# A change to a kernel

A Trainium2 kernel in raw Bass. Each change is traced through the code before it is run; then its result is given, and at the end why.

## The inputs

From the reference program:

~~~python
D_MODEL = 1024
BATCH = 1
SEQ = 256
DEPTH = 2
HGRN_HEADS = 8
HGRN_EXPAND = 128
HGRN_VDIM = 128
HGRN_KEY_WIDTH = HGRN_HEADS * HGRN_EXPAND
HGRN_VAL_WIDTH = HGRN_HEADS * HGRN_VDIM
HGRN_SCALE = HGRN_EXPAND ** -0.5
CHUNK = 64
F_MIN = 1e-6
CONV_CH = D_MODEL
CONV_K = 3
D_FF = 2816
N_EXPERTS = 8
TOP_K = 2
EPS = 1e-6
N_DENSE = (DEPTH + 1) // 2
N_MOE = DEPTH // 2
IN_SPLITS = (HGRN_KEY_WIDTH, HGRN_KEY_WIDTH, HGRN_VAL_WIDTH, HGRN_VAL_WIDTH,
             CONV_CH, CONV_CH, CONV_CH, D_MODEL, D_MODEL)
IN_WIDTH = sum(IN_SPLITS)
N_BRANCH = 4
BRANCH_W = 256
GM_GROUPS = 4
GM_CHUNK = 128
GM_GD = BRANCH_W // GM_GROUPS
POOL_WINDOWS = (2, 4, 8, 16)
POOL_GD = BRANCH_W // len(POOL_WINDOWS)
ATT_HEADS = 4
ATT_HD = BRANCH_W // ATT_HEADS
IDX_HEADS = 4
IDX_HD = 32
TOPK_MAX = 256
Q_BLOCK = 128
REL_BUCKETS = 32
REL_MAX_DIST = 128
CONV_K_2 = 31
IN_COLS = 2 * BRANCH_W + 4 * BRANCH_W + IDX_HEADS * IDX_HD + IDX_HD + IDX_HEADS + 2 * BRANCH_W + N_BRANCH * D_MODEL
def setup_inputs(seed=0):
    out = dict(first_inputs(seed))
    for name, value in second_inputs(seed + 1).items():
        if name != "x":
            out[name + "_2"] = value
    return out
def setup_inputs(seed=0):
    import zlib
    import numpy as np
    out = dict(_drawn_inputs(seed))
    spreads = {}
    factors = {'lower_bounds': 2.685, 'gm_v_g_2': 3.052, 'conv_ln_b_2': 4.691, 'conv_b_2': 3.182}
    for name, (base, spread) in spreads.items():
        noise = np.random.default_rng([zlib.crc32(name.encode()), seed]).standard_normal(out[name].shape)
        drawn = base * np.exp(spread * noise) if base else spread * noise
        out[name] = __import__('jax').numpy.asarray(drawn.astype(out[name].dtype))
    for name, factor in factors.items():
        out[name] = (out[name] * factor).astype(out[name].dtype)
    return out
~~~

## The kernel

This version passes the check below. Parts that the changes do not touch are left out, as marked.

~~~python
from contextlib import ExitStack, contextmanager
import numpy as np
import concourse.bass as bass
from concourse import mybir
F32 = mybir.dt.float32
F32R = mybir.dt.float32r
U8 = mybir.dt.uint8
I32 = mybir.dt.int32
ALU = mybir.AluOpType
ACT = mybir.ActivationFunctionType
AX = mybir.AxisListType.X
P = 128
S = 256
NT = S // P
D = 1024
KT = D // P
FF = 2816
FT = FF // P
NE = 8
# ... lines 20 to 25 left out
BW = 256
REST = 164
TOPK = 64
REL_BUCKETS = 32
SLAB = 2048
HALF = SLAB // 2
RING = 3
RAW = 6
LEAD = 2
# ... lines 35 to 49 left out
class Tiles:
# ... lines 51 to 53 left out
        self.made, self.count, self.events, self.known = {}, {}, {}, known
# ... lines 55 to 59 left out
    def up(self, name, event=None, n=1):
        s = self.prefix + name
        self.count[s] = self.count.get(s, 0) + n
        if event:
            self.events[event] = (s, self.count[s])
        return self.sem(s), n
    def at(self, event):
        s, v = self.known.get(event, (None, 1)) if self.known is not None else ("first_pass", 1)
        assert s, event
        return self.sem(s), v
# ... lines 70 to 72 left out
    def of(self, name):
        return self.sem(self.prefix + name)
# ... lines 75 to 93 left out
        self.XH = self.sb("XH", [P, KT, S], F32R)
        self.XL = self.sb("XL", [P, KT, S], F32R)
# ... lines 96 to 120 left out
        self.X = self.sb("X", [P, NT, D])
# ... lines 122 to 147 left out
        self.ident = self.sb("ident", [P, P])
# ... lines 149 to 152 left out
        self.ps = self.stack.enter_context(self.nc.psum_tensor("ps", [P, 8, CW], F32))
# ... lines 154 to 167 left out
        at = (SQ if n % 2 == 0 else SF) * SEG
        return self.Z[:, at:at + 2 * CW].rearrange("p (i c) -> p i c", i=2)
    def head(self, s, h):
        at = s * SEG + (h // 4) * (NT * CW) + (h % 4) * P
# ... lines 172 to 178 left out
        at = S - P * t
        return self.skew[h, at:at + P * (2 * S - 1)].rearrange("(p l) -> p l", p=P)[:, 0:S]
class Engine:
# ... lines 182 to 184 left out
        self.early, self.owed, self.finish = 0, 0, None
    def slot(self):
        return (self.n + self.shift) % RING
# ... lines 188 to 190 left out
    def again(self):
        kept = self.n
        self.n, self.shift, self.limit = 0, MOE_BASE, NE * FF_SLABS + LEAD
        with self.k.aside("again_"):
            yield
        self.n, self.shift, self.limit = kept, 0, N_SLABS
def first_groups(l):
# ... lines 198 to 206 stand in the diff
def probs(k):
    return k.XN[:].rearrange("p t d -> p (t d)").rearrange("p (s h q) -> p s h q", s=2, h=4)
def flat(v):
    return v.rearrange("p a b -> p (a b)")
class Sync(Engine):
    def slabs(self, upto, base=0):
        sp, k = self.eng, self.k
        while self.n < upto:
            slot = self.place_of()
            if self.n >= RAW:
                sp.wait_ge(k.of("pe_slab"), self.n - RAW + 1)
            for h in range(2):
                part = slice(h * HALF, (h + 1) * HALF)
                sp.dma_start(k.raw[:, slot, part], k.a["W"][base + self.n, :, part]).then_inc(k.of(f"land{slot}{h}"), 16)
            self.n += 1
    def program(self):
        sp, k = self.eng, self.k
        for t in range(NT):
# ... lines 225 to 230 stand in the diff
        with sp.If(more > 0):
            sp.wait_ge(*k.at("x.end_pe"))
            sp.wait_ge(*k.at("x.end_dve"))
            with self.again():
                self.slabs(self.limit, MOE_BASE)
            sp.wait_ge(*k.at("x2.end_dve"))
        self.slabs(N_SLABS)
        for t in range(NT):
            sp.wait_ge(*k.at(f"g21p.out{t}1"))
            sp.dma_start(k.out[t * P:(t + 1) * P, :], k.X[:, t, :]).then_inc(*k.up("d_out", "stored", 16))
        sp.wait_ge(*k.at("stored"))
class Scalar(Engine):
    def hi(self, count=1):
        act, k = self.eng, self.k
        for _ in range(count):
            if self.n == self.limit:
                return
            slot, at = self.slot(), self.place_of()
            if self.n >= RING:
                act.wait_ge(k.of("pe_slab"), self.n - RING + 1)
            for h in range(2):
                part = slice(h * HALF, (h + 1) * HALF)
                act.wait_ge(k.of(f"land{at}{h}"), 16 * (self.n // RAW + 1))
                act.activation(k.whi[:, slot, part], k.raw[:, at, part], ACT.Copy).then_inc(*k.up("act_hi"))
            self.n += 1
    def turned(self, tag, gain, n=KT, at=0, bank0=0, into=None):
        act, k = self.eng, self.k
        for b in range(n // 2):
            bank, j = k.ps[:, bank0 + b, :], at + 2 * b
            act.wait_ge(*k.at(f"{tag}.tp{b}"))
            if gain is None:
                act.activation((into or k.XH)[:, j:j + 2, :], bank.rearrange("p (a b) -> p a b", a=2), ACT.Copy).then_inc(*k.up("act_split", f"{tag}{b}.h"))
                continue
            act.activation(k.XH[:, j, :], bank[:, 0:S], ACT.Copy, scale=gain(2 * b))
# ... lines 265 to 289 stand in the diff
        act.wait_ge(*k.now("act_step"))
        act.activation(k.rsin, k.ss, ACT.Sqrt, scale=1.0 / D, bias=k.eps).then_inc(*k.up("act_step", f"{tag}.rms"))
    def hi_pair(self):
        self.hi(2 - self.early)
        self.early = 0
    def first_group(self, l, n):
        act, k = self.eng, self.k
        T, (s, g) = f"m{l}.", first_groups(l)[n]
# ... lines 298 to 301 left out
        if s == SF:
# ... lines 303 to 310 left out
            act.activation(KN[:, g, 1], src[:, 1], ACT.Sigmoid, scale=k.nrs[:, 1:2]).then_inc(*k.up("act_evac", first_event(l, s, g)))
# ... lines 312 to 314 left out
        act.activation(to[:, 1], src[:, 1], func, scale=k.rsin[:, 1:2]).then_inc(*k.up("act_evac", first_event(l, s, g)))
    def late_group(self, T, it, j):
        act, k = self.eng, self.k
        n = 3 * it + j
        bank = 2 * (n % 2)
# ... lines 320 to 322 left out
        act.activation(to[:, 1], src[:, 1], ACT.Copy, scale=k.rsin[:, 1:2]).then_inc(*k.up("act_evac", f"{T}ev{j}.{it}"))
    def head_inputs(self, T, it):
        act, k = self.eng, self.k
        for b in range(2):
# ... lines 327 to 332 left out
            act.activation(k.LFH[:, b], k.head(SF, 2 * it + b), ACT.Copy).then_inc(*k.up("act_split", f"{T}lfh{b}.{it}"))
# ... lines 334 to 336 left out
            act.activation(stage[:, 0, 2:4, :], k.head(SQ, 2 * it + b), ACT.Copy, scale=HGRN_SCALE).then_inc(*k.up("act_split", f"{T}qs{b}.{it}"))
    def head_turned(self, T, it):
        act, k = self.eng, self.k
        for b in range(2):
            act.wait_ge(*k.at(f"{T}tq{b}.{it}"))
            act.activation(k.KQ[:, b], k.ps[:, 4 + b, :], ACT.Copy).then_inc(*k.up("act_evac", f"{T}kq{b}.{it}"))
# ... lines 343 to 366 left out
    def conv_turned(self, T, n, bank):
# ... lines 368 to 371 left out
        act.activation(k.conv_in(n), k.ps[:, bank:bank + 2, :], ACT.Copy).then_inc(*k.up("act_evac", f"{T}c{n}.in"))
    def conv_split(self, T, g):
        act, k = self.eng, self.k
        act.wait_ge(*k.at(f"{T}c{2 * g + 1}.y"))
        act.activation(k.CVH[:, 4 * g:4 * g + 4, :], k.conv_out()[:, 4 * g:4 * g + 4, :], ACT.Copy).then_inc(*k.up("act_split", f"{T}cv{g}.h"))
    def mixer1(self, l):
        act, k = self.eng, self.k
        T = f"m{l}."
# ... lines 380 to 382 left out
        for n in range(6):
            self.hi_pair()
            self.first_group(l, n)
            if n == 0:
                act.wait_ge(*k.at(T + "lbs"))
                act.wait_ge(*k.at(T + "n.rms"))
                act.activation(flat(k.XN[:]), flat(k.ps[:, 4:8, :]), ACT.Copy).then_inc(*k.up("act_split", T + "lbd"))
# ... lines 390 to 416 left out
        act.activation(k.orn, k.oss, ACT.Sqrt, scale=1.0 / P, bias=k.eps).then_inc(*k.up("act_step", T + "orms"))
        act.wait_ge(*k.at(T + "ev1.2"))
        act.activation(k.seg(SGO), k.seg(SGO), ACT.Silu).then_inc(*k.up("act_step", T + "g"))
        self.hi()
        act.wait_ge(*k.at(T + "ev2.3"))
        act.activation(k.seg(SGB), k.seg(SGB), ACT.Sigmoid).then_inc(*k.up("act_step", T + "gb"))
        self.hi()
        gw = k.pcols[:, l * LCOLS + 16:l * LCOLS + 17]
        self.turned(T + "o", lambda i: gw, bank0=4)
        self.hi()
        act.wait_ge(*k.at(T + "ev0.3"))
        act.activation(k.seg(SGA), k.seg(SGA), ACT.Sigmoid).then_inc(*k.up("act_step", T + "ga"))
        self.hi(2)
# ... lines 430 to 436 stand in the diff
        act.wait_ge(*k.at(f"{T}.mm{g}"))
        if norm:
            src = k.ps[:, 2 * r:2 * r + NT, :]
            if g == 0:
                act.wait_ge(*k.at(f"{norm}.rs"))
            act.activation(k.SG[:, r, 0], src[:, 0, 0:S], ACT.Silu, scale=k.rsin[:, 0:1])
            act.activation(k.SG[:, r, 1], src[:, 1, 0:S], ACT.Silu, scale=k.rsin[:, 1:2]).then_inc(*k.up("act_gate", f"{T}.sg{g}"))
        else:
            act.activation(k.SG_[:, r:r + 1], k.ps[:, r:r + 1, 0:S], ACT.Silu).then_inc(*k.up("act_gate", f"{T}.sg{g}"))
    def turn(self, T, g, tiles):
        act, k = self.eng, self.k
        act.wait_ge(*k.at(f"{T}.tp{g}"))
        GH, src = (k.GH, k.ps[:, 6:8, 0:S]) if tiles == NT else (k.GH_, k.ps[:, 3, 0:S].rearrange("p (a b) -> p a b", a=2))
        act.activation(GH[:, 2 * g:2 * g + 2, :], src, ACT.Copy).then_inc(*k.up("act_split", f"{T}.gh{g}"))
    def up(self, T, tiles, norm=None, after_first=None):
        for g in range(FF_GROUPS):
            self.hi_pair()
            if g:
                self.turn(T, g - 1, tiles)
            self.gate(T, g, tiles, norm)
            if g < NT and after_first:
                after_first(g)
    def down(self, T, tiles, between=None):
# ... lines 460 to 472 left out
    def gathered(self, T, e, c):
        act, k = self.eng, self.k
        if c % 4 == 3:
            b = c // 4
            act.wait_ge(*k.at(f"{T}.ga{e}.{c}"))
            act.activation(k.XEH[:, 4 * b:4 * b + 4, :], k.ps[:, 6 + b, :].rearrange("p (a b) -> p a b", a=4), ACT.Copy).then_inc(*k.up("act_split", f"{T}.xh{e}.{b}"))
    def place(self, T, e, j):
        act, k = self.eng, self.k
        U = f"{T}.e{e}"
        if j == 1:
# ... lines 483 to 487 left out
            act.activation(k.gslot, k.ps[:, 3, S:S + 1], ACT.Copy).then_inc(*k.up("act_step", f"{U}.pt"))
        elif 1 < j < 2 + KT and e + 1 < NE:
            self.gathered(T, e + 1, j - 2)
    def distances(self, g):
# ... lines 492 to 495 left out
        act.activation(k.RB[:].rearrange("p t h l -> p (t h l)").rearrange("p (h l) -> p h l", h=4), k.ps[:, 4:8, :], ACT.Copy).then_inc(*k.up("act_step", "distc"))
    def experts(self, T):
# ... lines 498 to 500 left out
        for e in range(NE):
            U = f"{T}.e{e}"
# ... lines 503 to 505 left out
            act.activation(k.YH[:], flat(k.ps[:, 4:6, :]), ACT.Copy, scale=k.gslot).then_inc(*k.up("act_split", f"{U}.yh"))
    def moe(self):
# ... lines 508 to 515 left out
        with act.If(more > 0):
            act.wait_ge(*k.at("x.end_pe"))
            act.wait_ge(*k.at("x.end_dve"))
            with self.again():
                self.hi(LEAD)
                self.experts("x2")
# ... lines 522 to 529 stand in the diff
    def post(self, T, t, ready, src, junk):
        act, k = self.eng, self.k
        if t == 0:
            self.root_table()
        act.wait_ge(*k.at(f"{ready}{t}"))
        act.activation(junk, src(t), ACT.Square, accum_out=k.ss[:, t:t + 1]).then_inc(*k.up("act_step", f"{T}.ss{t}"))
        act.wait_ge(*k.now("act_step"))
        act.activation(k.rs[:, t:t + 1], k.ss[:, t:t + 1], ACT.Sqrt, scale=1.0 / D, bias=k.eps).then_inc(*k.up("act_step", f"{T}.rms{t}"))
# ... lines 538 to 542 left out
        self.finish = lambda t: self.post(T + "p", t, T + ".down", lambda t: flat(k.ps[:, 4 * t:4 * t + 2, :]), junk)
        self.down(T, NT)
    def wide_group(self, T, n):
        act, k = self.eng, self.k
        g, src = ORDER2[n], k.ps[:, 2 * (n % 2):2 * (n % 2) + NT, :]
        Z = k.Z2[:].rearrange("p (n t c) -> p n t c", t=NT, c=CW)
# ... lines 549 to 567 left out
    def mixer2(self, l):
        act, k = self.eng, self.k
        T = f"x{l}m."
        ps, pc, sm, rs = k.ps, k.pc2, k.small, k.rsin
        HP, CA, CB, QT, KTT, QI = k.HP, k.CA, k.CB, k.QT, k.KTT, k.QI
        Z = k.Z2[:].rearrange("p (n t c) -> p n t c", t=NT, c=CW)
        V = Z[:, 0, :, BW:]
# ... lines 575 to 583 left out
        self.early = 0
# ... lines 585 to 606 left out
        act.activation(HP[:, :, 30:], ps[:, 4, :].rearrange("p (c t) -> p c t", c=2), ACT.Copy).then_inc(*k.up("act_evac", T + "hp"))
# ... lines 608 to 611 left out
        act.activation(KTT[:], ps[:, 7, :].rearrange("p (c t) -> p c t", c=2), ACT.Copy).then_inc(*k.up("act_evac", T + "tc"))
# ... lines 613 to 615 left out
        act.activation(CB[:, 0, :], ps[:, 5, 0:S], ACT.Sqrt, scale=1.0 / BW, bias=k.eps).then_inc(*k.up("act_step", T + "sd"))
# ... lines 617 to 619 left out
        act.activation(vr, ss, ACT.Sqrt, scale=1.0 / BW, bias=k.eps).then_inc(*k.up("act_step", T + "vr"))
        act.wait_ge(*k.at(T + "ln"))
        for c in range(2):
            act.activation(CA[:, c, :], CA[:, c, :], ACT.Silu, scale=pc[:, 88 + c:89 + c], bias=pc[:, 90 + c:91 + c]).then_inc(*k.up("act_step", T + "conv"))
# ... lines 624 to 629 left out
        act.activation(CB[:], ps[:, 5, :].rearrange("p (c t) -> p c t", c=2), ACT.Copy).then_inc(*k.up("act_evac", T + "gout"))
# ... lines 631 to 635 left out
        act.activation(DT, ps[0:64, 5, :].rearrange("p (a b) -> p a b", a=2), ACT.Copy).then_inc(*k.up("act_evac", T + "dt0"))
# ... lines 637 to 639 left out
        act.activation(DT, ps[0:64, 5, :].rearrange("p (a b) -> p a b", a=2), ACT.Copy).then_inc(*k.up("act_evac", T + "dt1"))
# ... lines 641 to 643 left out
        for c in range(2):
            act.activation(HP[:, c, 0:S], ps[:, 7, c * S:(c + 1) * S], ACT.Copy, scale=pc[:, 96 + c:97 + c]).then_inc(*k.up("act_evac", T + "plout"))
# ... lines 646 to 649 left out
        act.activation(QT[:], ps[:, 6, :].rearrange("p (c t) -> p c t", c=2), ACT.Copy).then_inc(*k.up("act_evac", T + "aout"))
        for n, (done, src) in enumerate(((T + "conv", CA[:]), (T + "gout", CB[:]), (T + "plout", HP[:, :, 0:S]), (T + "aout", QT[:]))):
# ... lines 652 to 654 left out
            act.activation(k.XH[:, 2 * n:2 * n + 2, :], src, ACT.Copy).then_inc(*k.up("act_split", f"{T}xh{n}"))
        self.hi(4)
        self.turned(T + "y", None)
        self.hi(3)
        self.finish = lambda t: self.post(T + "p", t, T + "mm1.", lambda t: flat(ps[:, 4 + 2 * t:6 + 2 * t, :]), k.Z2[:, 0:D])
        self.finish(0)
        self.hi()
# ... lines 662 to 668 stand in the diff
        self.moe()
        for l in range(2):
            if l:
                act.wait_ge(*k.at("pc2n"))
# ... lines 673 to 675 left out
        self.finish(1)
class Vector(Engine):
    def lo(self, count=1):
        dve, k = self.eng, self.k
        for _ in range(count):
            if self.n == self.limit:
                return
            slot, at = self.slot(), self.place_of()
            for h in range(2):
                part = slice(h * HALF, (h + 1) * HALF)
                dve.wait_ge(k.of("act_hi"), 2 * self.n + h + 1)
                dve.tensor_tensor(k.wlo[:, at, part], k.raw[:, at, part], k.whi[:, slot, part], ALU.subtract).then_inc(*k.up("dve_lo"))
            self.n += 1
# ... lines 689 to 691 left out
    def turned(self, tag, gain, n=KT, at=0, bank0=0, into=None):
        dve, k = self.eng, self.k
        XH, XL = into or (k.XH, k.XL)
        for b in range(n // 2):
            bank, j = k.ps[:, bank0 + b, :], at + 2 * b
            dve.wait_ge(*k.at(f"{tag}{b}.h"))
            if gain is None:
                dve.tensor_tensor(XL[:, j:j + 2, :], bank.rearrange("p (a b) -> p a b", a=2), XH[:, j:j + 2, :], ALU.subtract).then_inc(*k.up("dve_split", f"{tag}{b}.l"))
                continue
            dve.scalar_tensor_tensor(out=k.XL[:, j, :], in0=bank[:, 0:S], scalar=gain(2 * b), in1=k.XH[:, j, :], op0=ALU.mult, op1=ALU.subtract)
            dve.scalar_tensor_tensor(out=k.XL[:, j + 1, :], in0=bank[:, S:], scalar=gain(2 * b + 1), in1=k.XH[:, j + 1, :], op0=ALU.mult,
# ... lines 703 to 725 stand in the diff
        self.rest_tiles(tag, gain)
        dve.wait_ge(*k.at(f"{tag}.rms"))
        dve.reciprocal(k.rsin, k.rsin).then_inc(*k.up("dve_step", f"{tag}.rs"))
    def add(self, T, t, ready, src):
        dve, k = self.eng, self.k
        dve.wait_ge(*k.at(f"{ready}{t}"))
        for h in range(2):
            x = k.X[:, t, h * CW:(h + 1) * CW]
            dve.tensor_tensor(x, src(t)[:, h, :], x, ALU.add).then_inc(*k.up("dve_x", f"{T}{t}{h}"))
    def lower_bounds(self, T, l):
        dve, k = self.eng, self.k
        a, e, s, lb = k.lb_a, k.lb_e, k.lb_s, k.lb
        both = s.rearrange("p (o c) -> p o c", o=1).broadcast_to([P, 2, KT])
        diag = k.E1[:].rearrange("p t l c -> p (t l) c")
        self.step(dve.tensor_tensor(s, a[:, 0], a[:, 1], ALU.max))
        dve.tensor_tensor(e, a, both, ALU.subtract).then_inc(*k.up("dve_step", T + "lbe"))
# ... lines 742 to 751 left out
        if l == 0:
            dve.wait_ge(*k.at("ident"))
# ... lines 754 to 767 left out
    def head_rest(self, T, it):
        dve, k = self.eng, self.k
        for b in range(2):
            dve.wait_ge(*k.at(f"{T}lfh{b}.{it}"))
            dve.tensor_tensor(k.LFL[:, b], k.head(SF, 2 * it + b), k.LFH[:, b], ALU.subtract).then_inc(*k.up("dve_split", f"{T}lfl{b}.{it}"))
    def decay(self, T, it, b):
# ... lines 774 to 776 left out
        for i in range(8):
            if i == 7:
                for t in range(NT):
                    x = dve.tensor_tensor(E[:, t, 7, :], E[:, t, 7, :], KQ[:, b, t * S + t * P:t * S + (t + 1) * P], ALU.mult)
                x.then_inc(*k.up("dve_gate", f"{T}x{b}.{it}"))
# ... lines 782 to 803 left out
    def conv_gate(self, T, g):
        dve, k = self.eng, self.k
        dve.wait_ge(*k.at(f"{T}ev1.{g}"))
        B = k.seg(SCB)[:, g]
        dve.tensor_tensor(B, B, k.seg(SCU)[:, g], ALU.mult).then_inc(*k.up("dve_gate", f"{T}bu{g}"))
# ... lines 809 to 822 left out
        dve.tensor_tensor(CV[:, 2 * n:2 * n + 2, :], CV[:, 2 * n:2 * n + 2, :], k.conv_in(n)[:, :, S:], ALU.mult).then_inc(*k.up("dve_gate", f"{T}c{n}.y"))
    def conv_rest(self, T, g):
        dve, k = self.eng, self.k
        at = slice(4 * g, 4 * g + 4)
        dve.wait_ge(*k.at(f"{T}cv{g}.h"))
        dve.tensor_tensor(k.CVL[:, at, :], k.conv_out()[:, at, :], k.CVH[:, at, :], ALU.subtract).then_inc(*k.up("dve_split", f"{T}cv{2 * g + 1}.l"))
    def mixer1(self, l):
        dve, k = self.eng, self.k
        T = f"m{l}."
        c0, ps, pc = l * LCOLS, k.ps, k.pcols
# ... lines 833 to 891 left out
            dve.tensor_tensor(YA[:, j], YA[:, j], YB[:, j], ALU.add).then_inc(*k.up("dve_gate", f"{T}merged{j}"))
# ... lines 893 to 898 left out
        self.owed = 1
        self.finish = lambda t: self.add(T + "out", t, T + "w2.mm", lambda t: ps[:, t:t + 3:2, :])
# ... lines 901 to 911 left out
    def turn(self, T, g, tiles):
# ... lines 913 to 915 left out
        dve.tensor_tensor(GL[:, 2 * g:2 * g + 2, :], src, GH[:, 2 * g:2 * g + 2, :], ALU.subtract).then_inc(*k.up("dve_split", f"{T}.gl{g}"))
    def up(self, T, tiles, norm=None, after_first=None):
        for g in range(FF_GROUPS):
            self.lo(2)
            if g:
                self.turn(T, g - 1, tiles)
            self.gate(T, g, tiles, norm)
            if g < NT and after_first:
                after_first(g)
    def down(self, T, tiles, between=None):
# ... lines 926 to 939 left out
        self.finish = lambda t: self.add("f0.out", t, "f0.down", lambda t: k.ps[:, 4 * t:4 * t + 2, :])
    def slots(self, T, e, POS):
# ... lines 942 to 944 left out
        x.then_inc(*k.up("dve_gate", f"{T}.pm{e}"))
    def gathered(self, T, e, c):
        dve, k = self.eng, self.k
        if c % 4 == 3:
            b = c // 4
            dve.wait_ge(*k.at(f"{T}.xh{e}.{b}"))
            dve.tensor_tensor(k.XEL[:, 4 * b:4 * b + 4, :], k.ps[:, 6 + b, :].rearrange("p (a b) -> p a b", a=4), k.XEH[:, 4 * b:4 * b + 4, :],
                              ALU.subtract).then_inc(*k.up("dve_split", f"{T}.xl{e}"))
    def scatter(self, T, e, t):
        dve, k = self.eng, self.k
        dve.wait_ge(*k.at(f"{T}.sc{e}.{t}"))
        dve.tensor_tensor(k.X[:, t, :], flat(k.ps[:, 4 + 2 * t:6 + 2 * t, :]), k.X[:, t, :], ALU.add).then_inc(*k.up("dve_x", f"{T}.add{e}.{t}"))
# ... lines 957 to 963 left out
    def experts(self, T, POS):
# ... lines 965 to 967 left out
        for c in range(KT):
            self.gathered(T, 0, c)
        for e in range(NE):
            U = f"{T}.e{e}"
            self.up(U, 1, None, (lambda t: self.scatter(T, e - 1, t)) if e else None)
            self.down(U, 1, lambda j: self.place(T, e, j, POS))
            dve.wait_ge(*k.at(f"{U}.yh"))
# ... lines 975 to 980 stand in the diff
        A, TM, RI = k.hot(1), k.mo[:, 292:294], k.small[:, 144:152]
        bc = lambda a: a.rearrange("p (t o) -> p t o", o=1).broadcast_to([P, NT, NE])
        self.step(dve.tensor_reduce(m, src, AX, ALU.max))
        for t in range(NT):
            x = dve.scalar_tensor_tensor(out=A[:, t, :], in0=src[:, t, :], scalar=m[:, t:t + 1], in1=RI, op0=ALU.is_equal, op1=ALU.mult)
        self.step(x)
        self.step(dve.tensor_reduce(TM, A, AX, ALU.max))
        self.step(dve.tensor_tensor(onehot, A, bc(TM), ALU.is_equal))
    def router_tables(self):
# ... lines 990 to 992 left out
        dve.tensor_scalar(k.small[:, 144:152], k.iota[:, 0:NE], -1.0, float(NE), ALU.mult, ALU.add).then_inc(*k.up("dve_step"))
        dve.wait_ge(*k.at("e.rw"))
        self.step(dve.tensor_copy(k.RWS[:, :, 0:NE], k.RW[:]))
        dve.tensor_tensor(k.RWS[:, :, NE:], k.RW[:], k.RWS[:, :, 0:NE], ALU.subtract).then_inc(*k.up("dve_step", "e.rws"))
# ... lines 997 to 1002 left out
    def moe(self):
        dve, k = self.eng, self.k
        ps, mo, rs = k.ps, k.mo, k.rsin
        self.rest_tiles("e.n", lambda i: k.pcols[:, LCOLS + 8 + i:LCOLS + 9 + i])
        LG, A, B, OH1, OH2, SEL = (k.hot(i) for i in range(6))
# ... lines 1008 to 1015 left out
        dve.tensor_copy(k.LT[0:2 * NE, :], ps[0:2 * NE, 6, 0:S]).then_inc(*k.up("dve_step", "e.ltc"))
# ... lines 1017 to 1088 left out
        self.finish = lambda t: self.post(T + "p", t, lambda t: flat(k.ps[:, 4 * t:4 * t + 2, :]), 0.5)
    def attend_logits(self, T, t, l):
# ... lines 1091 to 1097 left out
        for r in range(2):
            dve.scalar_tensor_tensor(out=LG[:, r:4:2, :], in0=k.ps[:, 6 + r, :].rearrange("p (b c) -> p b c", b=2), scalar=0.125, in1=k.RB[:, t, r:4:2, :], op0=ALU.mult,
                                     op1=ALU.add).then_inc(*k.up("dve_step", f"{T}lg{t}"))
# ... lines 1101 to 1104 left out
        dve.tensor_tensor(LG[:], LG[:], over_heads(mx), ALU.subtract).then_inc(*k.up("dve_step", f"{T}lm{t}"))
# ... lines 1106 to 1137 left out
    def mixer2(self, l):
        dve, k = self.eng, self.k
        T = f"x{l}m."
        ps, pc, sm = k.ps, k.pc2, k.small
        HP, CA, CB, SCO = k.HP, k.CA, k.CB, k.SCO
        Z = k.Z2[:].rearrange("p (n t c) -> p n t c", t=NT, c=CW)
        U, V, A, GT = Z[:, 0, :, 0:BW], Z[:, 0, :, BW:], Z[:, 3, :, 0:BW], Z[:, 3, :, BW:]
        WI = sm[:, 80:88].rearrange("p (t h) -> p t h", t=NT)
        REL = flat(k.XN[:]).rearrange("p (h t s) -> p h t s", h=4, t=NT)
        vr = sm[:, 98:100]
        self.norm_in(T + "n", lambda c: pc[:, 8 + c:9 + c])
        self.lo()
        self.lo()
# ... lines 1151 to 1156 stand in the diff
            for t in range(NT):
                if h == 0:
                    x = dve.tensor_scalar(SCO[:, t, :], REL[:, h, t], WI[:, t, h:h + 1], None, ALU.mult)
                else:
# ... lines 1161 to 1168 stand in the diff
            self.topk(T, r)
            if r % 2:
                self.lo()
        for j in range(0, 30, 6):
# ... lines 1173 to 1177 left out
        for c in range(2):
            x = dve.scalar_tensor_tensor(out=CA[:, c, :], in0=ps[:, 5, 0:S], scalar=-1.0 / BW, in1=CA[:, c, :], op0=ALU.mult, op1=ALU.add)
# ... lines 1180 to 1190 left out
        for t in range(NT):
            dve.scalar_tensor_tensor(out=V[:, t, :], in0=V[:, t, :], scalar=vr[:, t:t + 1], in1=k.gvb[:], op0=ALU.mult, op1=ALU.mult).then_inc(*k.up("dve_gate", T + "v"))
# ... lines 1193 to 1200 left out
        dve.tensor_tensor(U, U, V, ALU.mult).then_inc(*k.up("dve_gate", T + "g"))
# ... lines 1202 to 1210 left out
        for n, src in enumerate((CA[:], CB[:], HP[:, :, 0:S], k.QT[:])):
            dve.wait_ge(*k.at(f"{T}xh{n}"))
            dve.tensor_tensor(k.XL[:, 2 * n:2 * n + 2, :], src, k.XH[:, 2 * n:2 * n + 2, :], ALU.subtract).then_inc(*k.up("dve_split", f"{T}xl{n}"))
        Y = k.XN[:].rearrange("p t (h c) -> p t h c", h=2)
        TM = Z[:, 0:2].rearrange("p n t c -> p (n t c)").rearrange("p (t h c) -> p t h c", t=NT, h=2)
        dve.wait_ge(*k.at(T + "z11"))
        for n, branch in enumerate((3, 0, 1, 2)):
            banks = (0, 2) if n % 2 == 0 else (4, 6)
            self.lo()
            dve.wait_ge(*k.at(f"{T}br{n}"))
            for t in range(NT):
                x = dve.tensor_tensor(Y[:, t] if n == 0 else TM[:, t], ps[:, banks[t]:banks[t] + 2, :], Z[:, 4 + 2 * branch:6 + 2 * branch, t, :], ALU.mult)
            self.step(x, f"{T}y{n}")
            if n:
                for h in range(2):
                    x = dve.tensor_tensor(Y[:, :, h], Y[:, :, h], TM[:, :, h], ALU.add).then_inc(*k.up("dve_step", f"{T}Y{h}" if n == 3 else None))
                dve.wait_ge(*k.now("dve_step"))
        self.turned(T + "y", None)
        self.lo(3)
        self.owed = 1
        self.finish = lambda t: self.post(T + "p", t, lambda t: flat(ps[:, 4 + 2 * t:6 + 2 * t, :]), 1.0)
    def program(self):
# ... lines 1233 to 1239 stand in the diff
        self.mixer1(1)
        self.bias_rows()
        self.moe()
        for l in range(2):
# ... lines 1244 to 1248 left out
        self.finish(0)
        self.finish(1)
class Tensor(Engine):
    def slab(self, terms, event=None):
        pe, k = self.eng, self.k
        slot, at = self.slot(), self.place_of()
        pe.wait_ge(k.of("dve_lo"), 2 * self.n + 2)
# ... lines 1256 to 1264 left out
    def pair(self, first, second, events, split=None, between=None):
# ... lines 1266 to 1271 left out
        for t in range(NT):
            for s, terms in enumerate((first, second)):
                half = len(terms) // 2
                if between:
# ... lines 1276 to 1286 stand in the diff
                elif t == 1:
                    mm.then_inc(*k.up("pe_slab", events[1 + s]))
    def columns(self, half, bank, XH, XL, tiles=NT, step=1):
        return [(self.k.ps[:, bank + step * t, :], XH[:, 4 * half + c, t * P:(t + 1) * P], XL[:, 4 * half + c, t * P:(t + 1) * P],
                 slice(c * CW, (c + 1) * CW), half == 0 and c == 0, half == 1 and c == 3)
                for t in range(tiles) for c in range(4)]
    def rows(self, j, n, GH, GL, banks):
        return [(self.k.ps[:, banks[t][h], :], GH[:, 2 * j + c, t * P:(t + 1) * P], GL[:, 2 * j + c, t * P:(t + 1) * P],
                 slice(c * D + h * CW, c * D + (h + 1) * CW), j == 0 and c == 0, j == n - 1 and c == 1)
                for t in range(len(banks)) for c in range(2) for h in range(2)]
    def turned(self, tag, ready, src, n=KT, bank0=0, ready2=()):
        pe, k = self.eng, self.k
        for e in ready:
            pe.wait_ge(*k.at(e))
        for b in range(n // 2):
# ... lines 1302 to 1304 left out
            bank = k.ps[:, bank0 + b, :]
            for i in range(2):
                for t in range(NT):
                    mm = pe.transpose(bank[:, i * S + t * P:i * S + (t + 1) * P], src(2 * b + i, t), k.ident[:])
# ... lines 1309 to 1320 stand in the diff
        self.pair(first, second, events, None, lambda s: self.norm_tile(tag, 0) if s == 14 and tag else None)
    def project(self, event, bank, step=1, split=None, XH=None, XL=None, between=None):
        pe, k = self.eng, self.k
        for half in range(2):
            if split:
                pe.wait_ge(*k.at(f"{split}{2 * half + 1}.l"))
            self.slab(self.columns(half, bank, XH or k.XH, XL or k.XL, step=step), event if half else None)
            if between and half == 0:
# ... lines 1329 to 1348 left out
    def conv_turn(self, T, n, it, j):
        pe, k = self.eng, self.k
        g, bank = n // 2, 2 * ((3 * it + j) % 2)
# ... lines 1352 to 1359 left out
        mm.then_inc(*k.up("pe_turn", f"{T}c{n}.tp"))
    def head_turn(self, T, it):
        pe, k = self.eng, self.k
        for b in range(2):
# ... lines 1364 to 1372 left out
            mm.then_inc(*k.up("pe_turn", f"{T}tq{b}.{it}"))
# ... lines 1374 to 1418 left out
        T = f"m{l}."
# ... lines 1420 to 1478 left out
    def up(self, T, tiles, norm=None, after_first=None):
        pe, k = self.eng, self.k
        XH, XL = (k.XH, k.XL) if tiles == NT else (k.XEH, k.XEL)
        for g in range(FF_GROUPS):
            if g >= 3:
                pe.wait_ge(*k.at(f"{T}.gn{g - 3}"))
            if norm and g == 0:
                self.enter(norm, self.columns(0, 0, XH, XL), self.columns(1, 0, XH, XL), (None, f"{T}.mm0"))
            for half in range(2 if g or not norm else 0):
                self.slab(self.columns(half, tiles * (g % 3), XH, XL, tiles), f"{T}.mm{g}" if half else None)
            if g:
                self.turn(T, g - 1, tiles)
            if g < NT and after_first:
                after_first(g)
    def down(self, T, tiles, between=None, then=None):
        pe, k = self.eng, self.k
        GH, GL, banks = (k.GH, k.GL, ((0, 1), (4, 5))) if tiles == NT else (k.GH_, k.GL_, ((4, 5),))
# ... lines 1496 to 1540 left out
    def place(self, T, e, j, GATE):
        pe, k = self.eng, self.k
        U = f"{T}.e{e}"
# ... lines 1544 to 1552 left out
    def experts(self, T, GATE):
# ... lines 1554 to 1556 left out
        for e in range(NE):
            U = f"{T}.e{e}"
# ... lines 1559 to 1564 left out
            if e:
                pe.wait_ge(*k.at(f"{T}.add{e - 1}.0"))
                pe.wait_ge(*k.at(f"{T}.add{e - 1}.1"))
            self.down(U, 1, lambda j: self.place(T, e, j, GATE))
        for t in range(NT):
            self.scatter(T, NE - 1, t)
        k.events[f"{T}.end_pe"] = k.events[f"{T}.sc{NE - 1}.1"]
    def moe(self):
        pe, k = self.eng, self.k
        ps, mo = k.ps, k.mo
# ... lines 1575 to 1583 stand in the diff
        pe.wait_ge(*k.at("e.ltc"))
        for t in range(NT):
            mm = pe.transpose(ps[:, 7, t * 2 * NE:(t + 1) * 2 * NE], k.LT[0:2 * NE, t * P:(t + 1) * P], k.ident[0:2 * NE, 0:2 * NE])
        mm.then_inc(*k.up("pe_turn", "e.lg"))
        SEL, GATE = k.hot(5), mo[:, 180:196].rearrange("p (t e) -> p t e", e=NE)
# ... lines 1589 to 1591 left out
        pe.matmul(o[:, 0:NE], k.ltri[:, 0, :], SEL[:, 0, :], start=True, stop=True)
        pe.matmul(o[:, NE:2 * NE], k.ltri[:, 1, :], SEL[:, 0, :], start=True, stop=False)
        pe.matmul(o[:, NE:2 * NE], k.ltri[:, 0, :], SEL[:, 1, :], start=False, stop=True)
        pe.matmul(o[:, 2 * NE:3 * NE], k.ltri[:, 1, :], SEL[:, 0, :], start=True, stop=False)
        pe.matmul(o[:, 2 * NE:3 * NE], k.ltri[:, 1, :], SEL[:, 1, :], start=False, stop=True).then_inc(*k.up("pe_prod", "e.cum"))
# ... lines 1597 to 1599 left out
        with pe.If(more > 0):
            pe.wait_ge(*k.at("x.end_dve"))
# ... lines 1602 to 1604 left out
            pe.wait_ge(*k.at("x2.end_dve"))
    def ff2(self, T, then):
        self.up(T, NT, T + "n")
        self.down(T, NT, then=then)
# ... lines 1609 to 1615 left out
    def attend_turn(self, T, t):
# ... lines 1617 to 1624 left out
        mm.then_inc(*k.up("pe_turn", f"{T}pT{t}"))
# ... lines 1626 to 1630 left out
    def pool_windows(self, T, half):
# ... lines 1632 to 1637 left out
        mm.then_inc(*k.up("pe_prod", f"{T}d{half}"))
    def pool_project(self, T, half):
# ... lines 1640 to 1642 left out
        mm.then_inc(*k.up("pe_prod", f"{T}pj{half}"))
    def mixer2(self, l):
        pe, k = self.eng, self.k
        T = f"x{l}m."
        ps = k.ps
        Z = k.Z2[:].rearrange("p (n t c) -> p n t c", t=NT, c=CW)
        U, V = Z[:, 0, :, 0:BW], Z[:, 0, :, BW:]
        Q, K, VA, A = Z[:, 1, :, BW:], Z[:, 2, :, 0:BW], Z[:, 2, :, BW:], Z[:, 3, :, 0:BW]
        QN, KN4 = (k.LG[:, i, :].rearrange("p (t c) -> p t c", t=NT) for i in range(2))
        steps = iter(range(24))
        def main():
            n, half = divmod(next(steps), 2)
# ... lines 1655 to 1712 left out
        mm.then_inc(*k.up("pe_turn", T + "gtp"))
# ... lines 1714 to 1738 left out
        for n in range(4):
            banks = ((0, 1), (2, 3)) if n % 2 == 0 else ((4, 5), (6, 7))
# ... lines 1741 to 1752 left out
    def program(self):
# ... lines 1754 to 1758 left out
        self.norm_tile("g10n", 0)
        self.ff2("g10", "x0m.n")
        self.mixer2(0)
        self.ff2("g20", "g11n")
        self.ff2("g11", "x1m.n")
        self.mixer2(1)
        self.ff2("g21", None)
class Pool(Engine):
    def start(self):
        pool, k = self.eng, self.k
        pool.dma_start(k.pcols[:], k.a["pcols"]).then_inc(*k.up("d_pcols", "pcols", 16))
        pool.memset(k.ident[:], 0.0).then_inc(*k.up("pool_step", "ident0"))
# ... lines 1771 to 1776 stand in the diff
        pool.iota(k.iota_[:].bitcast(I32), pattern=[[1, P]], base=0, channel_multiplier=0).then_inc(*k.up("pool_step", "e.iota_"))
        pool.memset(k.ltri[:, 1:3, :], 1.0).then_inc(*k.up("pool_step", "e.ltri1"))
        pool.wait_ge(*k.at("e.ltri1"))
        pool.affine_select(out=k.ltri[:, 0, :], in_=k.ltri[:, 1, :], compare_op=ALU.is_gt, fill=0.0, base=0, pattern=[[1, P]],
                           channel_multiplier=-1).then_inc(*k.up("pool_step", "e.ltri"))
    def loads2(self):
        pool, k = self.eng, self.k
        pool.wait_ge(*k.at(f"m1.o1.{HEADS // 2 - 1}"))
# ... lines 1785 to 1789 left out
    def moe(self):
        pool, k = self.eng, self.k
        pool.wait_ge(*k.at("m1.out11"))
# ... lines 1793 to 1802 left out
        pool.dma_start(k.GB[:], k.a["final_norm"].rearrange("(o d) -> o d", o=1).broadcast_to([P, D])).then_inc(*k.up("d_fin", "fin.g", 16))
# ... lines 1804 to 1814 left out
    def layer2(self, l):
        pool, k = self.eng, self.k
        T = f"x{l}m."
# ... lines 1818 to 1823 left out
        self.post_gain(f"g1{l}p", ["fin.out11", "rb"] if l == 0 else ["g20p.out11"], "ffn1_post_g_2", l)
        self.post_gain(T + "p", [f"g1{l}p.out11"], "mix_post_g_2", l)
        self.causal(T + "s0", T + "s1", 0)
# ... lines 1827 to 1833 stand in the diff
        self.start()
        self.loads2()
        self.moe()
# ... lines 1837 to 1882 left out
def bucket_table():
    n = np.maximum(S - np.arange(2 * S), 0)
    half = REL_BUCKETS // 2
# ... lines 1886 to 1953 left out
~~~

## The check

Each version is built for the chip and then run in the instruction-level simulator with its race detector on. The run must end, and the outputs must be finite and agree with the reference within bounds. A version can fail by a data race, a semaphore race, a deadlock, NaN or inf, wrong values, a read of memory that it has not written, or a refusal by the build. The simulator fills memory that was never written with NaN and refuses most reads of bytes that still belong to an earlier tile. The race detector takes semaphore waits and drains, with what follows from them, as order. Queue order serves between TensorE's matmuls and transposes, except in the row-tile case below; on another engine it does not order a compute instruction's write after an earlier compute instruction's read, whatever the distance. It also counts as data races, when nothing orders them, two engines on one PSUM bank and 32-partition quadrant, reads included; two matmuls from different row tiles of one tiling mode into one bank and quadrant; and two Pool instructions in which different Q7 cores both read or both write the same 16 partitions, the cores being counted from each operand's start partition. A wait on an engine's compute instruction covers its earlier compute instructions. Most reads of SBUF or PSUM bytes last written under another tensor's name are refused, padding included.

## Change 1, to the kernel above

~~~diff
--- before.py
+++ after.py
@@ -198,9 +198,10 @@
     return [(SF, 0), (SF, 1), (SQ, 0), (SQ, 1), (SV, 0), (SV, 1)]
 def first_event(l, s, g):
     return f"m{l}.{'fvq'[s]}{g}"
-ENTRY = {"m0.n": ("x", 2, 6, 4), "f0n": ("m0.out", 4, 6, 4), "m1.n": ("f0.out", 2, 6, 4), "e.n": ("m1.out", 4, 6, 0), "g10n": ("fin.out", 2, 6, 8),
-         "x0m.n": ("g10p.out", 2, 6, 8), "g20n": ("x0m.p.out", 2, 4, 8), "g11n": ("g20p.out", 2, 6, 8),
-         "x1m.n": ("g11p.out", 2, 6, 8), "g21n": ("x1m.p.out", 2, 4, 8)}
+UP, OVER = (2, 3, 6, 7), (4, 5, 6, 7)
+ENTRY = {"m0.n": ("x", UP, UP, 4), "f0n": ("m0.out", OVER, OVER, 4), "m1.n": ("f0.out", UP, UP, 4), "e.n": ("m1.out", OVER, (4, 5, 0, 2), 0),
+         "g10n": ("fin.out", (0, 1, 2, 3), UP, 8), "x0m.n": ("g10p.out", UP, (3, 6, 7, 4), 8), "g20n": ("x0m.p.out", (0, 1, 2, 3), (2, 3, 4, 5), 8),
+         "g11n": ("g20p.out", UP, UP, 8), "x1m.n": ("g11p.out", UP, (3, 6, 7, 4), 8), "g21n": ("x1m.p.out", (0, 1, 2, 3), (2, 3, 4, 5), 8)}
 ORDER2 = [3, 0, 1, 2] + list(range(4, 12))
 def over_heads(v):
     return v.rearrange("p (h o) -> p h o", o=1).broadcast_to([P, 4, S])
@@ -225,6 +226,7 @@
             for h in range(2):
                 part = slice(h * CW, (h + 1) * CW)
                 sp.dma_start(k.X[:, t, part], k.a["x"][t * P:(t + 1) * P, part]).then_inc(*k.up(f"d_x{t}{h}", f"x{t}{h}", 16))
+            self.slabs(t + 1)
         self.slabs(MOE_BASE + NE * FF_SLABS + LEAD)
         sp.wait_ge(*k.at("e.flag"))
         more = sp.value_load(k.mo[0:1, 230:231].bitcast(I32), min_val=0, max_val=1)
@@ -265,25 +267,23 @@
             act.activation(k.XH[:, j + 1, :], bank[:, S:], ACT.Copy, scale=gain(2 * b + 1)).then_inc(*k.up("act_split", f"{tag}{b}.h"))
     def split_tile(self, tag, t, gain):
         act, k = self.eng, self.k
-        bank = ENTRY[tag][1 + t]
-        for h in range(2):
-            act.wait_ge(*k.at(f"{tag}.tp{t}{h}"))
-            for c in range(4):
-                x = act.activation(k.XH[:, 4 * h + c, t * P:(t + 1) * P], k.ps[:, bank + h, c * P:(c + 1) * P], ACT.Copy, scale=gain(4 * h + c))
-            x.then_inc(*k.up("act_split", f"{tag}.h{t}{h}"))
+        banks = ENTRY[tag][1 + t]
+        for p in range(KT // 2):
+            act.wait_ge(*k.at(f"{tag}.tp{t}{p}"))
+            for c in (2 * p, 2 * p + 1):
+                x = act.activation(k.XH[:, c, t * P:(t + 1) * P], k.ps[:, banks[p], c % 2 * P:(c % 2 + 1) * P], ACT.Copy, scale=gain(c))
+            x.then_inc(*k.up("act_split", f"{tag}.h{t}{p}"))
     def root_table(self):
         k = self.k
         self.eng.activation(k.rooted, k.eps, ACT.Sqrt)
     def norm_in(self, tag, gain):
         act, k = self.eng, self.k
-        if tag in ("m0.n", "f0n", "m1.n", "e.n"):
-            self.root_table()
         self.split_tile(tag, 0, gain)
         if self.finish:
             self.finish(1)
             self.finish = None
         self.hi()
-        self.early = 1
+        self.early = 0 if tag == "m0.n" else 1
         self.split_tile(tag, 1, gain)
         for t in range(NT):
             act.activation(k.XN[:, t, :], k.X[:, t, :], ACT.Square, accum_out=k.ss[:, t:t + 1]).then_inc(*k.up("act_step"))
@@ -430,7 +430,10 @@
         self.turned(T + "ya", None, KT // 2, 0, 4, k.CVH)
         self.hi(2)
         self.turned(T + "yb", None, KT // 2, KT // 2, 6, k.CVH)
-        self.hi(4)
+        self.hi(3)
+        if l:
+            self.root_table()
+        self.hi()
     def gate(self, T, g, tiles, norm):
         act, k = self.eng, self.k
         r = g % 3
@@ -522,8 +525,8 @@
             act.wait_ge(*k.at("x2.end_pe"))
             act.wait_ge(*k.at("x2.end_dve"))
         self.root_table()
-        act.wait_ge(*k.at("x.end_dve"))
-        for t in range(NT):
+        for t in range(NT):
+            act.wait_ge(*k.at("x.end_dve" if t else "x.end_dve0"))
             act.activation(k.XN[:, t, :], k.X[:, t, :], ACT.Square, accum_out=k.ss[:, t:t + 1]).then_inc(*k.up("act_step"))
             act.wait_ge(*k.now("act_step"))
             act.activation(k.rs[:, t:t + 1], k.ss[:, t:t + 1], ACT.Sqrt, scale=1.0 / D, bias=k.eps).then_inc(*k.up("act_step", f"fin.rms{t}"))
@@ -662,7 +665,8 @@
     def program(self):
         act, k = self.eng, self.k
         act.wait_ge(*k.at("ones1"))
-        self.hi(LEAD)
+        self.root_table()
+        self.hi()
         self.mixer1(0)
         self.ffn1()
         self.mixer1(1)
@@ -703,23 +707,25 @@
                                      op1=ALU.subtract).then_inc(*k.up("dve_split", f"{tag}{b}.l"))
     def rest_tile(self, tag, t, gain):
         dve, k = self.eng, self.k
-        bank = ENTRY[tag][1 + t]
-        for h in range(2):
-            dve.wait_ge(*k.at(f"{tag}.h{t}{h}"))
-            for c in range(4):
-                j = 4 * h + c
-                x = dve.scalar_tensor_tensor(out=k.XL[:, j, t * P:(t + 1) * P], in0=k.ps[:, bank + h, c * P:(c + 1) * P], scalar=gain(j),
-                                             in1=k.XH[:, j, t * P:(t + 1) * P], op0=ALU.mult, op1=ALU.subtract)
-            x.then_inc(*k.up("dve_split", f"{tag}.l{t}{h}"))
+        banks = ENTRY[tag][1 + t]
+        for p in range(KT // 2):
+            dve.wait_ge(*k.at(f"{tag}.h{t}{p}"))
+            for c in (2 * p, 2 * p + 1):
+                x = dve.scalar_tensor_tensor(out=k.XL[:, c, t * P:(t + 1) * P], in0=k.ps[:, banks[p], c % 2 * P:(c % 2 + 1) * P], scalar=gain(c),
+                                             in1=k.XH[:, c, t * P:(t + 1) * P], op0=ALU.mult, op1=ALU.subtract)
+            x.then_inc(*k.up("dve_split", f"{tag}.l{t}{p}"))
     def rest_tiles(self, tag, gain):
         if self.finish:
             self.finish(0)
         self.rest_tile(tag, 0, gain)
+        added = tag in ("f0n", "m1.n", "e.n")
+        if added:
+            self.finish(1)
         self.lo(self.owed)
         self.owed = 0
-        if self.finish:
+        if self.finish and not added:
             self.finish(1)
-            self.finish = None
+        self.finish = None
         self.rest_tile(tag, 1, gain)
     def norm_in(self, tag, gain):
         dve, k = self.eng, self.k
@@ -975,6 +981,7 @@
             dve.scalar_tensor_tensor(out=k.YL[:], in0=flat(k.ps[:, 4:6, :]), scalar=k.gslot, in1=k.YH[:], op0=ALU.mult, op1=ALU.subtract).then_inc(*k.up("dve_split", f"{U}.yl"))
         for t in range(NT):
             self.scatter(T, NE - 1, t)
+        k.events[f"{T}.end_dve0"] = k.events[f"{T}.add{NE - 1}.0"]
         k.events[f"{T}.end_dve"] = k.events[f"{T}.add{NE - 1}.1"]
     def first_max(self, src, m, onehot):
         dve, k = self.eng, self.k
@@ -1151,6 +1158,8 @@
         dve.wait_ge(*k.at(T + "idxn"))
         self.step(dve.tensor_scalar(sm[:, 80:88], sm[:, 80:88], 0.5, None, ALU.mult))
         self.lo()
+        dve.wait_ge(*k.at(T + "z3"))
+        dve.tensor_tensor(A, A, GT, ALU.mult).then_inc(*k.up("dve_gate", T + "h"))
         self.lo()
         dve.wait_ge(*k.at(T + "rel"))
         for h in range(4):
@@ -1161,8 +1170,6 @@
                     x = dve.scalar_tensor_tensor(out=SCO[:, t, :], in0=REL[:, h, t], scalar=WI[:, t, h:h + 1], in1=SCO[:, t, :], op0=ALU.mult, op1=ALU.add)
             self.step(x, T + "s0" if h == 3 else None)
         self.lo()
-        dve.wait_ge(*k.at(T + "z3"))
-        dve.tensor_tensor(A, A, GT, ALU.mult).then_inc(*k.up("dve_gate", T + "h"))
         dve.memset(HP[:, :, 0:30], 0.0).then_inc(*k.up("dve_step"))
         dve.wait_ge(*k.now("dve_step"))
         for r in range(TOPK // 8):
@@ -1233,7 +1240,8 @@
         dve, k = self.eng, self.k
         dve.memset(k.eps, EPS).then_inc(*k.up("dve_step"))
         dve.memset(k.ones1[:], 1.0).then_inc(*k.up("dve_step", "ones1"))
-        self.lo(LEAD)
+        self.lo()
+        self.owed = 1
         self.mixer1(0)
         self.router_tables()
         self.ffn1()
@@ -1276,11 +1284,11 @@
                     between(8 * t + 4 * s)
                 if t == 0:
                     pe.wait_ge(k.of("dve_lo"), 2 * (self.n - 2 + s) + 2)
-                if split:
-                    pe.wait_ge(*k.at(f"{split}.l{t}{1 if half == KT else s}"))
                 for i, term in enumerate(terms[t * half:(t + 1) * half]):
                     if between and i:
                         between(8 * t + 4 * s + 4 * i / half)
+                    if split and i % 2 == 0:
+                        pe.wait_ge(*k.at(f"{split}.l{t}{i // 2 if half == KT else 2 * s + i // 2}"))
                     mm = self.term(slots[s], ats[s], *term)
                 if t == 0 and s == 1 and events[0]:
                     mm.then_inc(*k.up("pe_prod", events[0]))
@@ -1309,12 +1317,15 @@
             mm.then_inc(*k.up("pe_turn", f"{tag}.tp{b}"))
     def norm_tile(self, tag, t):
         pe, k = self.eng, self.k
-        ready, bank = ENTRY[tag][0], ENTRY[tag][1 + t]
-        for h in range(2):
-            pe.wait_ge(*k.at(f"{ready}{t}{h}"))
-            for c in range(4):
-                mm = pe.transpose(k.ps[:, bank + h, c * P:(c + 1) * P], k.X[:, t, (4 * h + c) * P:(4 * h + c + 1) * P], k.ident[:])
-            mm.then_inc(*k.up("pe_turn", f"{tag}.tp{t}{h}"))
+        ready, banks = ENTRY[tag][0], ENTRY[tag][1 + t]
+        for p in range(KT // 2):
+            if p % 2 == 0:
+                pe.wait_ge(*k.at(f"{ready}{t}{p // 2}"))
+            if t and p == 0:
+                pe.wait_ge(*k.at(f"{tag}.l03"))
+            for c in (2 * p, 2 * p + 1):
+                mm = pe.transpose(k.ps[:, banks[p], c % 2 * P:(c % 2 + 1) * P], k.X[:, t, c * P:(c + 1) * P], k.ident[:])
+            mm.then_inc(*k.up("pe_turn", f"{tag}.tp{t}{p}"))
     def enter(self, tag, first, second, events):
         self.pair(first, second, (None,) + events, tag, lambda s: self.norm_tile(tag, 1) if s == ENTRY[tag][3] else None)
     def leave(self, tag, first, second, events):
@@ -1575,9 +1586,9 @@
         self.norm_tile("e.n", 1)
         pe.wait_ge(*k.at("e.rws"))
         for c in range(KT):
-            if c % 4 == 0:
-                pe.wait_ge(*k.at(f"e.n.l0{c // 4}"))
-                pe.wait_ge(*k.at(f"e.n.l1{c // 4}"))
+            if c % 2 == 0:
+                pe.wait_ge(*k.at(f"e.n.l0{c // 2}"))
+                pe.wait_ge(*k.at(f"e.n.l1{c // 2}"))
             pe.matmul(ps[0:2 * NE, 6, 0:S], k.RWS[:, c, :], k.XH[:, c, :], start=c == 0, stop=False)
             mm = pe.matmul(ps[0:2 * NE, 6, 0:S], k.RWS[:, c, :], k.XL[:, c, :], start=False, stop=c == KT - 1)
         mm.then_inc(*k.up("pe_prod", "e.lt"))
@@ -1771,6 +1782,7 @@
         pool.wait_ge(*k.at("ident0"))
         pool.affine_select(out=k.ident[:], in_=k.ident[:], compare_op=ALU.not_equal, fill=1.0, base=0, pattern=[[-1, P]],
                            channel_multiplier=1).then_inc(*k.up("pool_step", "ident"))
+        pool.wait_ge(k.of("act_hi"), 2 * RING)
         pool.dma_start(k.mload[:], k.a["cum_sums"]).then_inc(*k.up("d_mload", "mload", 16))
         pool.dma_start(k.mask_load[:], k.a["level_masks"]).then_inc(*k.up("d_mask_load", "mask_load", 16))
         pool.dma_start(k.RW[:], k.a["router_w"].rearrange("o (k p) e -> p (o k) e", p=P)).then_inc(*k.up("d_rw", "e.rw", 16))
@@ -1827,7 +1839,7 @@
         self.causal(T + "n0", T + "n1", 0)
         self.post_gain(f"g2{l}p", [T + "p.out11"], "ffn2_post_g_2", l)
         if l == 0:
-            pool.wait_ge(*k.at("g20n.l11"))
+            pool.wait_ge(*k.at("g20n.l13"))
             pool.dma_start(k.pc2[:], k.a["pc2"][1]).then_inc(*k.up("d_pc2", "pc2n", 16))
             pool.wait_ge(*k.at("g20p.out11"))
     def program(self):
~~~

### Trace

1. Hunks in order.
- `ENTRY`: per tile, four PSUM banks instead of two.
- Sync: slabs 0 and 1 are loaded among the x tiles.
- ACT `split_tile`: four pair events `h{t}{p}`. `norm_in` loses `root_table`, and `early` is 0 for m0.n.
- ACT mixer1 tail: `hi(4)` becomes `hi(3)`, a root table if `l`, then `hi()`.
- ACT fin: tile 0 waits `x.end_dve0`.
- ACT program: root table and one `hi`.
- DVE `rest_tile`: pair events. `rest_tiles`: `finish(1)` comes earlier for three tags.
- DVE experts: new event `end_dve0`.
- DVE mixer2: `A*GT` moves up.
- DVE program: one `lo`, `owed = 1`.
- PE `pair`: a wait per pair of terms. `norm_tile`: wait on `l03`, four banks. Router: waits per pair.
- Pool: a wait on `act_hi` of 6, and `g20n.l13`.

2. Do the pair indices agree? For p=0..3 the columns are c=2p, 2p+1, at offsets 0 and 128 of `banks[p]`. PE, ACT and DVE use the same formula. PE waits `ready{t}{p//2}` at p=0 and p=2; columns 0..3 lie in X half 0 and 4..7 in half 1, so each read is covered. In `pair` with `columns`, half is 4: s=0 gives `l{t}0`, `l{t}1`; s=1 gives `2*s+i//2` = 2, 3, matching chunk `4*half+c`. Where half is KT, the caller in mixer2 is left out; `i//2` fits terms running c=0..7.

3. Does one bank ever serve two engines? PE writes both transposes of a bank before `tp{t}{p}`, ACT waits it, DVE waits `h{t}{p}`. ACT moves to the next bank while DVE reads this one. The Trainium skill's PSUM page says to guard by bank and quadrant, and each bank here has one owner at a time. Tile 1 may reuse tile 0's banks, since `pe.wait_ge(*k.at(f"{tag}.l03"))` covers DVE's reads and, through `h03`, ACT's. Closed.

4. Are the added banks of tile 0 free in `leave` (step 14 is t=1, s=1, i=2)? For f0n, OVER adds 6, 7, last used by `yb`; tile 0's second slab already needed those splits. The w2 outputs sit in 0, 2 and 1, 3. For m1.n, x0m.n, x1m.n and g11n, UP adds 6, 7, the `turn` banks. Group 10 used 2, 3 (10 % 3 = 1). Tile 0's last rows consume the final GH/GL before step 14, and the down outputs are 0, 1 and 4, 5. For g20n and g21n, banks 0..3 held the `y` transposes, consumed through XH/XL by tile 0's products; the outputs are 4..7. For g10n, `fin.out` follows every expert gate and scatter, so 0..3 are drained. The explicit split waits inside some of these calls are left out, but the operands named require them.

5. Does g10n's bank 0 clash with the pair's own output? `columns(0, 0, ...)` writes tile 0 to bank 0 and tile 1 to bank 1. The first term waits `l00`, which is bank 0's last read. Bank 1 is written only at t=1, after `l03`. g20n and g21n are the same. Tile 1 uses 2, 3, 6, 7 or 2..5, off both outputs; banks 4, 5 of x0m.p tile 0 were read before `out0`, which tile 0's transposes awaited.

6. Tile 1 of x0m.n is (3,6,7,4). Bank 4 held tile 1's down output; it is written at p=3, after `g10p.out11`, so both post reads are done. Bank 3 gets p=0, and a t=1 term waits `l10` first, so a small product using bank 3 would find it drained. Bank 2 is avoided. The output banks of the unseen slab are left out; the old placement already kept tile 1 off 2 and 3.

7. e.n tile 1 is (4,5,0,2). Banks 0, 2 held w2 tile 0, whose reads precede `m1.out0{h}`. DVE's add for tile 1 reads 1, 3, off these. The router product goes to bank 6, last read for tile 0 before `l03`, and waits each `l0`, `l1` by c//2. Closed.

8. Does the start hang? Sync issues x0, slab 0, x1, slab 1, then the rest. ACT: `hi` slab 0, split tile 0, `hi` slab 1, split tile 1, then `hi(2)` for slabs 2, 3. DVE: `lo` slab 0, rest tile 0, `lo(1)` slab 1, rest tile 1. PE: waits `dve_lo` 2, uses l00, l01, and at step 4 calls `norm_tile(1)` before the slab-1 wait. It needs `l03`, which DVE makes before slab 1. No cycle. Old lead 2+1+1 equals new 1+1+2, and `lo` totals 2 both ways.

9. Can Pool's wait on `act_hi` of 6 hang? Each slab gives 2, so slab 2 is needed. Its `hi` follows `norm_in`, whose inputs are X, `ident`, `pcols` and `eps`, all issued before that Pool line. With n=2 < RING there is no `pe_slab` wait. Only ACT raises that semaphore, so no foreign increment meets it. ACT's mixer1 opening is left out; the visible part depends on nothing Pool withholds.

10. Earlier `finish(1)` for f0n, m1.n, e.n: it waits the w2 or down event of tile 1, which PE issued before the next pair. The following `lo` waits ACT's `hi`, which waits only on tile 0's transposes. No cycle. `self.finish = None` without condition clears the closure after its use, and at m0.n resets what was already None.

11. Fin: ACT squares tile 0 after `add7.0`, while PE may run scatter 1. X tile 0 is final unless the second pass runs, and that branch waits `x2.end_dve`. XN as junk: gathers end with expert 7's, made during expert 6's `place` (`e + 1 < NE`), well before. The scatter operands' storage is left out; visible uses are YH and YL.

12. Moved `A*GT`: can `z3` need DVE work now behind it? `ORDER2[0]` is 3, so z3 is the first wide group. DVE has by then done `lo(owed)`, two `lo`s and one after `idxn`, beyond the first three slabs. ACT's order between z3 and rel is partly left out, but rel's removed precedence is no producer of z3. The operands are the same after the same wait, and `h` only arrives earlier.

13. `root_table` reads `k.eps`, memset by DVE before `ones1`, which ACT awaits. The function results do not change: the Trainium skill's ScalarE page says the back end places table loads. `g20n.l13` is the last pair event, so the pc2 reload still follows all gain reads. An unseen line naming an old `l11` would mean less than before, but none is printed.

14. The riskiest new access is tile 1's transposes over banks just read for tile 0; `l03` closes it, and the bank-0 reuse closes with `l00`. No fault follows from the printed lines. Residual doubt lies in the left-out mixer bank choices. The forecast is a pass.

Verdict before the run: it passes the check (chance of passing: 77 in 100).

### Result

The version passed the check. It also gave the right result on a Trainium2 chip.

## Why change 1 passed

A near version failed with a data race:

~~~text
PsumBankConflict: PSUM bank conflict (core 0): Activation READ(ps) and the earlier PE WRITE(ps) both use PSUM bank 2, partitions 0-31, and nothing orders them: the earlier instruction is PE instruction #4 and engine Activation is only synchronized with PE instructions through #2.
Prior Instruction I-16033 :  PE Matmult out=[dt.float32@ps_set+1408:[[4096, 128], [1, 128]]] in=[dt.float32@ident_set:[[128, 128], [1, 128]], dt.float32@X_set+384:[[2048, 128], [1, 128]]] start_tensor_calc=True stop_tensor_calc=True is_transpose=True tile_size=(128, 128) tile_position=(0, 0)  update:S[pe_turn]++1
[cut]
~~~

From that version to this one:

~~~diff
--- before.py
+++ after.py
@@ -199,7 +199,8 @@
 def first_event(l, s, g):
     return f"m{l}.{'fvq'[s]}{g}"
-ENTRY = {"m0.n": ("x", 2, 6, 4), "f0n": ("m0.out", 4, 6, 4), "m1.n": ("f0.out", 2, 6, 4), "e.n": ("m1.out", 4, 6, 0), "g10n": ("fin.out", 2, 6, 8),
-         "x0m.n": ("g10p.out", 2, 6, 8), "g20n": ("x0m.p.out", 2, 4, 8), "g11n": ("g20p.out", 2, 6, 8),
-         "x1m.n": ("g11p.out", 2, 6, 8), "g21n": ("x1m.p.out", 2, 4, 8)}
+UP, OVER = (2, 3, 6, 7), (4, 5, 6, 7)
+ENTRY = {"m0.n": ("x", UP, UP, 4), "f0n": ("m0.out", OVER, OVER, 4), "m1.n": ("f0.out", UP, UP, 4), "e.n": ("m1.out", OVER, (4, 5, 0, 2), 0),
+         "g10n": ("fin.out", (0, 1, 2, 3), UP, 8), "x0m.n": ("g10p.out", UP, (3, 6, 7, 4), 8), "g20n": ("x0m.p.out", (0, 1, 2, 3), (2, 3, 4, 5), 8),
+         "g11n": ("g20p.out", UP, UP, 8), "x1m.n": ("g11p.out", UP, (3, 6, 7, 4), 8), "g21n": ("x1m.p.out", (0, 1, 2, 3), (2, 3, 4, 5), 8)}
 ORDER2 = [3, 0, 1, 2] + list(range(4, 12))
 def over_heads(v):
@@ -267,9 +268,9 @@
     def split_tile(self, tag, t, gain):
         act, k = self.eng, self.k
-        bank = ENTRY[tag][1 + t]
+        banks = ENTRY[tag][1 + t]
         for p in range(KT // 2):
             act.wait_ge(*k.at(f"{tag}.tp{t}{p}"))
             for c in (2 * p, 2 * p + 1):
-                x = act.activation(k.XH[:, c, t * P:(t + 1) * P], k.ps[:, bank + c // 4, c % 4 * P:(c % 4 + 1) * P], ACT.Copy, scale=gain(c))
+                x = act.activation(k.XH[:, c, t * P:(t + 1) * P], k.ps[:, banks[p], c % 2 * P:(c % 2 + 1) * P], ACT.Copy, scale=gain(c))
             x.then_inc(*k.up("act_split", f"{tag}.h{t}{p}"))
     def root_table(self):
@@ -707,9 +708,9 @@
     def rest_tile(self, tag, t, gain):
         dve, k = self.eng, self.k
-        bank = ENTRY[tag][1 + t]
+        banks = ENTRY[tag][1 + t]
         for p in range(KT // 2):
             dve.wait_ge(*k.at(f"{tag}.h{t}{p}"))
             for c in (2 * p, 2 * p + 1):
-                x = dve.scalar_tensor_tensor(out=k.XL[:, c, t * P:(t + 1) * P], in0=k.ps[:, bank + c // 4, c % 4 * P:(c % 4 + 1) * P], scalar=gain(c),
+                x = dve.scalar_tensor_tensor(out=k.XL[:, c, t * P:(t + 1) * P], in0=k.ps[:, banks[p], c % 2 * P:(c % 2 + 1) * P], scalar=gain(c),
                                              in1=k.XH[:, c, t * P:(t + 1) * P], op0=ALU.mult, op1=ALU.subtract)
             x.then_inc(*k.up("dve_split", f"{tag}.l{t}{p}"))
@@ -1317,10 +1318,12 @@
     def norm_tile(self, tag, t):
         pe, k = self.eng, self.k
-        ready, bank = ENTRY[tag][0], ENTRY[tag][1 + t]
+        ready, banks = ENTRY[tag][0], ENTRY[tag][1 + t]
         for p in range(KT // 2):
             if p % 2 == 0:
                 pe.wait_ge(*k.at(f"{ready}{t}{p // 2}"))
+            if t and p == 0:
+                pe.wait_ge(*k.at(f"{tag}.l03"))
             for c in (2 * p, 2 * p + 1):
-                mm = pe.transpose(k.ps[:, bank + c // 4, c % 4 * P:(c % 4 + 1) * P], k.X[:, t, c * P:(c + 1) * P], k.ident[:])
+                mm = pe.transpose(k.ps[:, banks[p], c % 2 * P:(c % 2 + 1) * P], k.X[:, t, c * P:(c + 1) * P], k.ident[:])
             mm.then_inc(*k.up("pe_turn", f"{tag}.tp{t}{p}"))
     def enter(self, tag, first, second, events):
~~~

The change raises an event after each pair of column transposes, so a reader may start on pair p while PE already writes pair p+1. That is safe only if the two pairs lie in different banks. `banks[p]` with `c % 2 * P` gives every pair of a tile its own bank.

The near version kept `bank + c // 4` with the same per-pair waits. Pairs 0 and 1 then shared bank 2. After `tp00` (PE instruction #2, the second transpose), ACT could read columns 0 and 1 while PE's instruction #4 wrote column 3. The message shows this: `ps_set+1408` is 2·512 + 3·128, so bank 2, column 3, from `X_set+384`, and ACT is ordered only through #2.

The rule comes from the PSUM skill page and the check: two engines on one bank and quadrant need an order, even at disjoint columns.

Spreading over four banks made tile 1 reuse tile 0's banks. `pe.wait_ge(*k.at(f"{tag}.l03"))` protects that: DVE's `l03` follows all its tile-0 reads and, through `h03`, ACT's. Its removal alone was not run. The older kernel was safe because its event came after all four transposes of a bank.

The trace in hindsight. The forecast was right, and step 3 decided it: "Does one bank ever serve two engines?" met the near version's very fault and closed it with one bank per pair, and `l03` for reuse.

Step 10's "waits only on tile 0's transposes" is too narrow: the printed `hi` also waits on `pe_slab` and on the slab's landing, though its conclusion held. Step 2's offsets 0 and 128, step 5's banks and step 8's lead sums (2+1+1 = 1+1+2) recount correctly.

Steps 2, 4, 6, 9, 11 and 12 rested partly on left-out lines: the x0m.n pair's terms, the split waits of `leave`'s callers (the printed `leave` itself passes `None` for `split`), the output banks in mixer2, ACT's mixer1 opening, the scatter operands and ACT's order between z3 and rel. The pass settles those doubts for the simulator; the chip run gave the right result.

To carry over. When a completion event is split into finer pieces so that a reader starts earlier, check that the pieces still being written lie in other PSUM banks than the piece being read, and that any bank reused for the next tile waits on the last reader.
